# Final unit of the output projection: last token block finished by a hand-ordered tail, with the final norm's weight applied early

A Trainium2 kernel in Tile, reviewed for correctness before it was run.

## The reference

~~~python
import jax, jax.numpy as jnp
from jax import lax
import numpy as np
D_MODEL = 1024
BATCH = 1
SEQ = 1024
DEPTH = 1
DEC_BATCH = 1
DEC_SEQ = 32
PAST_LEN = 512
CHUNK = 64
CONV_W = 4
D_LRU = D_MODEL
LRU_HEADS = 8
LRU_BLOCK = D_LRU // LRU_HEADS
LRU_C = 8.0
D_SSD = D_MODEL
SSD_HEADS = 16
SSD_HEAD_DIM = D_SSD // SSD_HEADS
SSD_GROUPS = 2
SSD_HPG = SSD_HEADS // SSD_GROUPS
SSD_STATE = 128
D_XBC = D_SSD + 2 * SSD_GROUPS * SSD_STATE
D_MIX = D_LRU + D_SSD
IN_COLS = 2 * D_LRU + D_XBC + D_SSD + SSD_HEADS
EPS = 1e-6
kernel_name = "hawk_ssd_parallel_streaming_encoder_step"
def rmsnorm(x, g):
    xf = x.astype(jnp.float32)
    y = xf * lax.rsqrt(jnp.mean(xf * xf, axis=-1, keepdims=True) + EPS)
    return (y * g.astype(jnp.float32)).astype(x.dtype)
def causal_conv(u, buf, w, b):
    L = u.shape[1]
    ext = jnp.concatenate([buf.astype(u.dtype), u], axis=1)
    out = b + sum(ext[:, k:k + L] * w[k] for k in range(CONV_W))
    return out, ext[:, L:]
def block_diag(u, w, b):
    Bsz, L, _ = u.shape
    uh = u.reshape(Bsz, L, LRU_HEADS, LRU_BLOCK)
    return jnp.einsum('blhi,hij->blhj', uh, w).reshape(Bsz, L, D_LRU) + b
def rg_lru(u, h0, w_a, b_a, w_x, b_x, lam, start):
    L = u.shape[1]
    uf = u.astype(jnp.float32)
    r = jax.nn.sigmoid(block_diag(uf, w_a.astype(jnp.float32), b_a.astype(jnp.float32)))
    i = jax.nn.sigmoid(block_diag(uf, w_x.astype(jnp.float32), b_x.astype(jnp.float32)))
    log_a = -LRU_C * r * jax.nn.softplus(-lam.astype(jnp.float32))
    a = jnp.exp(log_a)
    mult = jnp.sqrt(-jnp.expm1(2.0 * log_a))
    reset = (start + jnp.arange(L)) == 0
    mult = jnp.where(reset[None, :, None], 1.0, mult)
    bv = mult * (i * uf)
    bv = bv.at[:, 0].add(a[:, 0] * h0.astype(jnp.float32))
    def combine(p, q):
        return p[0] * q[0], q[0] * p[1] + q[1]
    _, h = lax.associative_scan(combine, (a, bv), axis=1)
    return h, h[:, -1]
def segsum(x):
    T = x.shape[-1]
    xr = jnp.broadcast_to(x[..., :, None], x.shape + (T,))
    xr = jnp.where(jnp.tril(jnp.ones((T, T), bool), -1), xr, 0.0)
    s = jnp.cumsum(xr, axis=-2)
    return jnp.where(jnp.tril(jnp.ones((T, T), bool)), s, -jnp.inf)
def ssd_scan(x, dA, Bm, Cm, s0, q):
    b_, l = x.shape[:2]
    c = l // q
    x = x.reshape(b_, c, q, SSD_GROUPS, SSD_HPG, SSD_HEAD_DIM)
    Bm = Bm.reshape(b_, c, q, SSD_GROUPS, SSD_STATE)
    Cm = Cm.reshape(b_, c, q, SSD_GROUPS, SSD_STATE)
    A = dA.reshape(b_, c, q, SSD_GROUPS, SSD_HPG).transpose(0, 3, 4, 1, 2)
    A_cs = jnp.cumsum(A, axis=-1)
    Lm = jnp.exp(segsum(A))
    CB = jnp.einsum('bclgn,bcsgn->bcgls', Cm, Bm)
    y_diag = jnp.einsum('bcgls,bgkcls,bcsgkp->bclgkp', CB, Lm, x)
    decay_states = jnp.exp(A_cs[..., -1:] - A_cs)
    states = jnp.einsum('bcsgn,bgkcs,bcsgkp->bcgkpn', Bm, decay_states, x)
    states = jnp.concatenate([s0[:, None], states], axis=1)
    chunk_A = jnp.pad(A_cs[..., -1], ((0, 0), (0, 0), (0, 0), (1, 0)))
    decay_chunk = jnp.exp(segsum(chunk_A))
    new_states = jnp.einsum('bgkzc,bcgkpn->bzgkpn', decay_chunk, states)
    start_states, final = new_states[:, :-1], new_states[:, -1]
    y_off = jnp.einsum('bclgn,bcgkpn,bgkcl->bclgkp', Cm, start_states, jnp.exp(A_cs))
    y = (y_diag + y_off).reshape(b_, l, SSD_GROUPS, SSD_HPG, SSD_HEAD_DIM)
    return y, final
def mixer_layer(x, c, buf_lru, h_lru, buf_ssd, s_ssd, start, q, p):
    Bsz, L, _ = x.shape
    mod = jax.nn.silu(c) @ p['w_ada'] + p['b_ada']
    shift, scale, gate = jnp.split(mod, 3, axis=-1)
    hn = rmsnorm(x, p['norm_g']) * (1.0 + scale[:, None]) + shift[:, None]
    proj = hn @ p['w_in']
    lru_x, lru_g, xbc, z, dt_raw = jnp.split(
        proj, [D_LRU, 2 * D_LRU, 2 * D_LRU + D_XBC, 2 * D_LRU + D_XBC + D_SSD], axis=-1)
    u, new_buf_lru = causal_conv(lru_x, buf_lru, p['lru_conv_w'], p['lru_conv_b'])
    h, new_h = rg_lru(u, h_lru, p['lru_w_a'], p['lru_b_a'], p['lru_w_x'], p['lru_b_x'],
                      p['lru_lambda'], start)
    y_lru = h.astype(x.dtype) * jax.nn.silu(lru_g)
    xbc_c, new_buf_ssd = causal_conv(xbc, buf_ssd, p['ssd_conv_w'], p['ssd_conv_b'])
    xbc_c = jax.nn.silu(xbc_c).astype(jnp.float32)
    xs, Bm, Cm = jnp.split(xbc_c, [D_SSD, D_SSD + SSD_GROUPS * SSD_STATE], axis=-1)
    xs = xs.reshape(Bsz, L, SSD_GROUPS, SSD_HPG, SSD_HEAD_DIM)
    Bm = Bm.reshape(Bsz, L, SSD_GROUPS, SSD_STATE)
    Cm = Cm.reshape(Bsz, L, SSD_GROUPS, SSD_STATE)
    dt = jax.nn.softplus(dt_raw.astype(jnp.float32) + p['ssd_dt_bias'].astype(jnp.float32))
    dt = dt.reshape(Bsz, L, SSD_GROUPS, SSD_HPG)
    A = -jnp.exp(p['ssd_a_log'].astype(jnp.float32)).reshape(SSD_GROUPS, SSD_HPG)
    y, new_s = ssd_scan(xs * dt[..., None], dt * A, Bm, Cm, s_ssd.astype(jnp.float32), q)
    y = y + p['ssd_d'].astype(jnp.float32).reshape(SSD_GROUPS, SSD_HPG)[:, :, None] * xs
    yz = y.reshape(Bsz, L, D_SSD) * jax.nn.silu(z.astype(jnp.float32))
    yz = yz.reshape(Bsz, L, SSD_GROUPS, D_SSD // SSD_GROUPS)
    y_ssd = rmsnorm(yz, p['ssd_norm_g'].reshape(SSD_GROUPS, D_SSD // SSD_GROUPS))
    y_ssd = y_ssd.reshape(Bsz, L, D_SSD).astype(x.dtype)
    mix = jnp.concatenate([y_lru, y_ssd], axis=-1) @ p['w_out']
    out = x + gate[:, None] * mix
    return (out, new_buf_lru, new_h.astype(x.dtype), new_buf_ssd, new_s.astype(x.dtype))
def setup_inputs(seed: int = 0) -> dict:
    key = jax.random.key(seed)
    ks = jax.random.split(key, 32)
    nrm = lambda k, s, sc: jax.random.normal(k, s, jnp.float32) * sc
    a0 = jax.random.uniform(ks[20], (DEPTH, D_LRU), jnp.float32, 0.9, 0.999)
    dt0 = jnp.exp(jax.random.uniform(ks[21], (DEPTH, SSD_HEADS), jnp.float32,
                                     np.log(1e-3), np.log(1e-1)))
    return {
        'x_prompt': nrm(ks[0], (BATCH, SEQ, D_MODEL), 1.0),
        'x_sample': nrm(ks[1], (DEC_BATCH, DEC_SEQ, D_MODEL), 1.0),
        'c_prompt': nrm(ks[2], (BATCH, D_MODEL), 1.0),
        'c_sample': nrm(ks[3], (DEC_BATCH, D_MODEL), 1.0),
        'state_lru_conv': nrm(ks[4], (DEPTH, DEC_BATCH, CONV_W - 1, D_LRU), 1.0),
        'state_lru_h': nrm(ks[5], (DEPTH, DEC_BATCH, D_LRU), 1.0),
        'state_ssd_conv': nrm(ks[6], (DEPTH, DEC_BATCH, CONV_W - 1, D_XBC), 1.0),
        'state_ssd': nrm(ks[7], (DEPTH, DEC_BATCH, SSD_GROUPS, SSD_HPG, SSD_HEAD_DIM, SSD_STATE), 0.1),
        'norm_g': 1.0 + nrm(ks[8], (DEPTH, D_MODEL), 0.02),
        'w_ada': nrm(ks[9], (DEPTH, D_MODEL, 3 * D_MODEL), 0.5 * D_MODEL ** -0.5),
        'b_ada': nrm(ks[10], (DEPTH, 3 * D_MODEL), 0.01),
        'w_in': nrm(ks[11], (DEPTH, D_MODEL, IN_COLS), D_MODEL ** -0.5),
        'lru_conv_w': nrm(ks[12], (DEPTH, CONV_W, D_LRU), CONV_W ** -0.5),
        'lru_conv_b': nrm(ks[13], (DEPTH, D_LRU), 0.01),
        'lru_w_a': nrm(ks[14], (DEPTH, LRU_HEADS, LRU_BLOCK, LRU_BLOCK), LRU_BLOCK ** -0.5),
        'lru_b_a': nrm(ks[15], (DEPTH, D_LRU), 0.01),
        'lru_w_x': nrm(ks[16], (DEPTH, LRU_HEADS, LRU_BLOCK, LRU_BLOCK), LRU_BLOCK ** -0.5),
        'lru_b_x': nrm(ks[17], (DEPTH, D_LRU), 0.01),
        'lru_lambda': jnp.log(a0) - jnp.log1p(-a0),
        'ssd_conv_w': nrm(ks[18], (DEPTH, CONV_W, D_XBC), CONV_W ** -0.5),
        'ssd_conv_b': nrm(ks[19], (DEPTH, D_XBC), 0.01),
        'ssd_dt_bias': dt0 + jnp.log(-jnp.expm1(-dt0)),
        'ssd_a_log': jnp.log(jax.random.uniform(ks[22], (DEPTH, SSD_HEADS), jnp.float32, 1.0, 16.0)),
        'ssd_d': 1.0 + nrm(ks[23], (DEPTH, SSD_HEADS), 0.1),
        'ssd_norm_g': 1.0 + nrm(ks[24], (DEPTH, D_SSD), 0.02),
        'w_out': nrm(ks[25], (DEPTH, D_MIX, D_MODEL), D_MIX ** -0.5),
        'final_norm_g': 1.0 + nrm(ks[26], (D_MODEL,), 0.02),
    }
def reference(x_prompt, x_sample, c_prompt, c_sample, state_lru_conv, state_lru_h,
              state_ssd_conv, state_ssd, norm_g, w_ada, b_ada, w_in, lru_conv_w, lru_conv_b,
              lru_w_a, lru_b_a, lru_w_x, lru_b_x, lru_lambda, ssd_conv_w, ssd_conv_b,
              ssd_dt_bias, ssd_a_log, ssd_d, ssd_norm_g, w_out, final_norm_g):
    xp, xs = x_prompt, x_sample
    bp = xp.shape[0]
    lc_p, lh_p, sc_p, ss_p = [], [], [], []
    lc_s, lh_s, sc_s, ss_s = [], [], [], []
    for l in range(DEPTH):
        p = {'norm_g': norm_g[l], 'w_ada': w_ada[l], 'b_ada': b_ada[l], 'w_in': w_in[l],
             'lru_conv_w': lru_conv_w[l], 'lru_conv_b': lru_conv_b[l],
             'lru_w_a': lru_w_a[l], 'lru_b_a': lru_b_a[l], 'lru_w_x': lru_w_x[l],
             'lru_b_x': lru_b_x[l], 'lru_lambda': lru_lambda[l],
             'ssd_conv_w': ssd_conv_w[l], 'ssd_conv_b': ssd_conv_b[l],
             'ssd_dt_bias': ssd_dt_bias[l], 'ssd_a_log': ssd_a_log[l], 'ssd_d': ssd_d[l],
             'ssd_norm_g': ssd_norm_g[l], 'w_out': w_out[l]}
        xp, a1, a2, a3, a4 = mixer_layer(
            xp, c_prompt,
            jnp.zeros((bp, CONV_W - 1, D_LRU), xp.dtype), jnp.zeros((bp, D_LRU), xp.dtype),
            jnp.zeros((bp, CONV_W - 1, D_XBC), xp.dtype),
            jnp.zeros((bp, SSD_GROUPS, SSD_HPG, SSD_HEAD_DIM, SSD_STATE), xp.dtype),
            0, CHUNK, p)
        xs, b1, b2, b3, b4 = mixer_layer(
            xs, c_sample, state_lru_conv[l], state_lru_h[l], state_ssd_conv[l], state_ssd[l],
            PAST_LEN, xs.shape[1], p)
        lc_p.append(a1); lh_p.append(a2); sc_p.append(a3); ss_p.append(a4)
        lc_s.append(b1); lh_s.append(b2); sc_s.append(b3); ss_s.append(b4)
    y_prompt = rmsnorm(xp, final_norm_g)
    y_sample = rmsnorm(xs, final_norm_g)
    return (y_prompt, y_sample,
            jnp.stack(lc_p), jnp.stack(lh_p), jnp.stack(sc_p), jnp.stack(ss_p),
            jnp.stack(lc_s), jnp.stack(lh_s), jnp.stack(sc_s), jnp.stack(ss_s))
_drawn_inputs = setup_inputs
def setup_inputs(seed=0):
    import zlib
    import numpy as np
    out = dict(_drawn_inputs(seed))
    spreads = {}
    factors = {'lru_b_a': 26.518,
     'lru_b_x': 8.0,
     'ssd_conv_b': 3.297,
     'ssd_d': 8.0,
     'ssd_norm_g': 27.243,
     'final_norm_g': 7.664}
    for name, (base, spread) in spreads.items():
        noise = np.random.default_rng([zlib.crc32(name.encode()), seed]).standard_normal(out[name].shape)
        drawn = base * np.exp(spread * noise) if base else spread * noise
        out[name] = __import__('jax').numpy.asarray(drawn.astype(out[name].dtype))
    for name, factor in factors.items():
        out[name] = (out[name] * factor).astype(out[name].dtype)
    return out
~~~

## The kernel before

This version passed the check below.

Parts that the change does not touch are left out, as marked.

~~~python
from contextlib import ExitStack
import concourse.bass as bass
import concourse.tile as tile
from concourse import mybir
from concourse._compat import with_exitstack
from concourse.masks import make_identity
F32 = mybir.dt.float32
F32R = mybir.dt.float32r
AF = mybir.ActivationFunctionType
OP = mybir.AluOpType
D = 1024
T = 1024
TS = 32
KT = 8
Q = 128
NCH = 8
TW = 1060
S0 = 1028
RAW = TW + 3
EPS = 1e-6
BLK = ((0, 384), (384, 384), (768, 290))
OBLK = ((0, 352), (352, 384), (736, 324))
OW = 384
P_NG, P_BADA, P_LCW, P_LCB = 0, 8, 32, 64
P_BA, P_BX, P_LAM = 72, 80, 88
P_SCW, P_SCB, P_SD, P_SNG, P_FG = 96, 144, 156, 164, 172
P_LH, P_LCS, P_SCS = 180, 188, 212
P_DTB, P_ALOG = 248, 264
NPAR = 280
FIRST = (24, 25, 26)
LOADS = "x00 x02 x04 x06 w s w s w s x10 x14 s d s s s x20 x24 s".split()
PROG = (
# ... lines 33 to 47 left out
def encoder_step(ctx: ExitStack, tc: tile.TileContext, a, o):
    nc = tc.nc
    PS = bass.MemoryType.PSUM
    left = tc.using_default_side("left")
    ctx.enter_context(left)
    const = ctx.enter_context(tc.tile_pool(name="const", bufs=1))
    wpool = ctx.enter_context(tc.tile_pool(name="wpool", bufs=2))
    psum = ctx.enter_context(tc.tile_pool(name="psum", bufs=4, space=PS))
    dram = ctx.enter_context(tc.tile_pool(name="dram", bufs=1, space=bass.MemoryType.DRAM))
    dma = nc.sync.dma_start
    def pbank(shape, name, tag="g"):
        return psum.tile(shape, F32, name=name, tag=tag)
    cT = const.tile([128, KT, 2], F32, name="cT")
    par = const.tile([128, NPAR], F32, name="par")
    def pc(base, i=0, n=1):
        return par[:, base + i:base + i + n]
    ident = const.tile([128, 128], F32, name="ident")
    ones = const.tile([128, 160], F32, name="ones")
    eps = const.tile([128, 1], F32, name="eps")
    ge = const.tile([128, 128], F32, name="ge")
    sel = const.tile([128, 32], F32, name="sel")
    def fetch_unit(src):
        raw = wpool.tile([128, KT, 128], F32, name="wraw", tag="wraw", bufs=3)
        dma(raw, src)
        return raw
    def split_unit(raw, eng=nc.vector):
        hi = wpool.tile([128, KT, 128], F32R, name="whi", tag="whi", bufs=3)
        nc.scalar.copy(hi, raw)
        lo = wpool.tile([128, KT, 128], F32R, name="wlo", tag="wlo", bufs=3)
# ... lines 77 to 80 left out
    sc = const.tile([128, KT, 32], F32, name="sc")
    Acol = const.tile([128, KT, 2], F32, name="Acol")
    gate = const.tile([128, KT, 2], F32, name="gate")
    b1 = const.tile([128, KT], F32, name="b1")
# ... lines 85 to 96 left out
    def chunks(n):
        return [(c, t, min(128, n - t)) for c, t in enumerate(range(0, n, 128))]
    def token_rstd(rs, acc, n, name):
        ps = pbank([128, 4], name)
        for c, t, L in chunks(n):
            nc.tensor.matmul(ps[0:L, c:c + 1], lhsT=acc[:, t:t + L], rhs=ones[:, 0:1], start=True, stop=True)
        f = n // 128
        for (c0, c1, L) in ((0, f, 128), (f, f + 1, n % 128)):
            if L:
                nc.scalar.activation(rs[0:L, c0:c1], ps[0:L, c0:c1], AF.Sqrt, scale=1.0 / D, bias=eps[0:L])
                nc.vector.reciprocal(rs[0:L, c0:c1], rs[0:L, c0:c1])
    def spread(rs, n, name):
        bc = pbank([128, n], name)
        for c, t, L in chunks(n):
# ... lines 111 to 113 left out
    with tc.using_default_side("right"):
        rpool = ctx.enter_context(tc.tile_pool(name="rpool", bufs=1))
    hpool = ctx.enter_context(tc.tile_pool(name="hpool", bufs=1))
    hb = [hpool.tile([128, KT, 2, n], F32R, name=f"hb{b}", tag=f"hb{b}") for b, (_, n) in enumerate(BLK)]
    cpool_cm = tc.tile_pool(name="cpool", bufs=1)
    cpool = cpool_cm.__enter__()
    st_cm = tc.tile_pool(name="startup", bufs=1)
    st = st_cm.__enter__()
    XB = ((0, 384), (384, 384), (768, 288))
    xin, xsq, xcol, xbc = {}, {}, {}, {}
    def load_x(b, k):
        c0, n = XB[b]
        if k == 0:
            xin[b] = st.tile([128, KT, n], F32, name=f"x{b}", tag="x", bufs=2)
        k1 = k + (4 if b else 2)
        return dma(xin[b][:, k:k1, :], a["xh"][:, k:k1, c0:c0 + n])
    def square_x(b, k):
        n = XB[b][1]
        if k == 0:
            xsq[b, 0] = st.tile([128, 2, 384], F32, name="xacc", tag="xacc", bufs=2)[:, :, 0:n]
        else:
            xsq[b, k] = cpool.tile([128, 2, 384], F32, name="xsq", tag="u", bufs=2)[:, :, 0:n]
# ... lines 136 to 149 left out
    def root_x(b):
        xcol[b] = st.tile([128, 4], F32, name="xrs", tag="xrs", bufs=2)
# ... lines 152 to 184 left out
    EV = {0: ((0, 384, 0, 0),), 1: ((0, 384, 384, 0),), 2: ((0, 256, 768, 0), (256, 288, S0, 1))}
    def shift_bias(banks):
        sb = wpool.tile([128, 2], F32, name="sb", tag="sb", bufs=3)
        nc.vector.tensor_copy(sb, banks[2][:, 288:290])
        return sb
    def evacuate(dst, off, func, banks, P, order, sb=None):
        sb = sb or shift_bias(banks)
        for b in order:
            for (s, e, d, w) in EV[b]:
                nc.scalar.activation(dst[0:P, off + d:off + d + e - s], banks[b][0:P, s:e], func,
                                     bias=sb[0:P, w:w + 1])
    def project(w, order=(2, 0, 1), banks=None):
        banks = dict(banks or {})
        for b in order:
# ... lines 199 to 202 left out
    cso = const.tile([128, 20, 2, 3], F32, name="cso")
    wdt = st.tile([128, KT, 16], F32, name="wdt")
    wdp = st.tile([128, KT, 32], F32, name="wdp")
    wda = st.tile([128, 2, KT, 32], F32, name="wda")
    dtp = st.tile([128, TW], F32, name="dtp")
    dsb = st.tile([128, 2], F32, name="dsb")
    root = st.tile([128, 1], F32, name="root")
    shift = st.tile([128, KT, 2], F32, name="shift")
# ... lines 211 to 227 left out
    def raw_tile(unit, state, tag="raw"):
        raw = cpool.tile([128, RAW], F32, name="raw", tag=tag, bufs=2 if tag == "raw" else 1)
# ... lines 230 to 238 left out
    E = mybir.EngineType
    with tc.manual_schedule(engines={E.SP, E.PE, E.Activation, E.DVE, E.Pool}):
# ... lines 241 to 260 left out
        def load_next():
            t = left_loads[0]
            if t == "s":
# ... lines 264 to 266 left out
                sraw.append(st.tile([128, 2, KT, 128], F32, name="sraw", tag="sraw", bufs=3))
# ... lines 268 to 296 left out
        for t in PROG:
# ... lines 298 to 325 left out
            elif c == "H":
                hi = wpool.tile([128, KT, 128], F32R, name="whi", tag="whi", bufs=3)
                nc.scalar.copy(hi, ws[n])
                spares.append(hi)
            elif c == "L":
                lo = wpool.tile([128, KT, 128], F32R, name="wlo", tag="wlo", bufs=3)
# ... lines 332 to 342 left out
            elif c == "o":
                g = n // KT
                if rows[g] is None:
                    rows[g] = st.tile([128, D], F32, name=("srow", "hrow")[g], tag="row", bufs=1)
# ... lines 347 to 380 left out
    dtv = const.tile([128, 9, 16], F32, name="dtv")
# ... lines 382 to 389 left out
    dt_tm = const.tile([128, 9, 16], F32, name="dt_tm")
    w_tm = const.tile([128, 9, 16], F32, name="w_tm")
    dec_bc = const.tile([128, 10, 16], F32, name="dec_bc")
    sp8 = const.tile([128, 8], F32, name="sp8")
    sp8n = const.tile([128, 8], F32, name="sp8n")
    sp16n = const.tile([128, 8], F32, name="sp16n")
    dA_d = dram.tile([16, TW], F32, name="dA_d")
    E_d = dram.tile([16, TW], F32, name="E_d")
# ... lines 398 to 406 left out
    def conv(raw, wcol, bcol):
        u = cpool.tile([128, TW], F32, name="u", tag="u", bufs=2)
# ... lines 409 to 414 left out
    ss_cm = tc.tile_pool(name="ssdc", bufs=1)
    st_cm.__exit__(None, None, None)
    scn = ss_cm.__enter__()
    CT = scn.tile([128, 2, TW], F32, name="CT")
    CBm = scn.tile([128, 2, TW], F32, name="CBm")
    B_tm = scn.tile([128, 2, 9, 128], F32, name="B_tm")
    mask = scn.tile([128, TW], F32, name="mask")
    nc.gpsimd.memset(mask, 1.0)
    nc.gpsimd.affine_select(out=mask[:, 0:T], in_=mask[:, 0:T], pattern=[[0, 8], [1, 128]],
                            compare_op=OP.is_gt, fill=0.0, base=0, channel_multiplier=-1)
    nc.gpsimd.affine_select(out=mask[:, S0:TW], in_=mask[:, S0:TW], pattern=[[1, 32]],
                            compare_op=OP.is_gt, fill=0.0, base=0, channel_multiplier=-1)
    nc.gpsimd.memset(CBm[:, :, T:TW], 0.0)
    yz_d = dram.tile([8, 128, TW], F32, name="yz_d")
    tw_cm = tc.tile_pool(name="ssdw", bufs=1)
    tw = tw_cm.__enter__()
    def softplus(buf, out, v, w):
        t1, t2, t3 = (buf[:, i * w:(i + 1) * w] for i in range(3))
        nc.scalar.activation(t1, v, AF.Abs)
        nc.scalar.activation(t1, t1, AF.Exp, scale=-1.0)
        nc.vector.tensor_scalar(t2, t1, 2.0, None, op0=OP.add)
        nc.vector.reciprocal(t2, t2)
        nc.vector.tensor_mul(t1, t1, t2)
        nc.vector.tensor_mul(t2, t1, t1)
        nc.vector.tensor_scalar(t3, t2, 1.0 / 17, 1.0 / 15, op0=OP.mult, op1=OP.add)
        for d in (13, 11, 9, 7, 5, 3, 1):
            nc.vector.tensor_mul(t3, t3, t2)
            nc.vector.tensor_scalar(t3, t3, 1.0 / d, None, op0=OP.add)
        nc.vector.scalar_tensor_tensor(t3, t1, 2.0, t3, op0=OP.mult, op1=OP.mult)
        nc.vector.scalar_tensor_tensor(out, v, 0.0, t3, op0=OP.max, op1=OP.add)
    def dt_chain():
        buf = tw.tile([128, TW], F32, name="dtbuf", tag="y", bufs=1)
        flat = [t.rearrange("p c h -> p (c h)") for t in (dt_tm, w_tm, dtv)]
        softplus(buf, flat[0], flat[2], 144)
        nega = buf[:, 0:16]
        nc.scalar.activation(nega, pc(P_ALOG, 0, 16), AF.Exp)
        nc.vector.tensor_scalar(nega, nega, -1.0, None, op0=OP.mult)
        dA = buf[:, 144:288]
        nc.vector.tensor_mul(dA.rearrange("p (c h) -> p c h", h=16), dt_tm, nega[:, None, :].to_broadcast([128, 9, 16]))
        ps = pbank([128, 2, 144], "cs")
        nc.tensor.matmul(ps[:, 0, :], lhsT=ge, rhs=dA, start=True, stop=True)
        nc.tensor.matmul(ps[:, 1, :], lhsT=ones[:, 0:128], rhs=dA, start=True, stop=True)
        Ee = buf[:, 288:432]
        cs = buf[:, 432:576]
# ... lines 459 to 466 left out
        rows = tw.tile([128, TW], F32, name="dtrows", tag="E", bufs=1)
        nc.gpsimd.memset(rows[:, 0:328], 0.0)
        for i, (t, dst) in enumerate(((dA, dA_d), (Ee, E_d))):
            o0 = 164 * i
            pt = pbank([128, 160], "dtT2")
            nc.tensor.transpose(pt[:, 0:128], t[:, 0:128], ident)
            nc.tensor.transpose(pt[0:16, 128:160], t[0:32, 128:144], ident[0:32, 0:32])
            nc.vector.tensor_copy(rows[:, o0:o0 + 128], pt[:, 0:128])
            nc.vector.tensor_copy(rows[0:16, o0 + 132:o0 + 164], pt[0:16, 128:160])
            for c in range(NCH):
                dma(dst[:, c * 128:(c + 1) * 128], rows[c * 16:(c + 1) * 16, o0:o0 + 128])
            dma(dst[:, T:TW], rows[0:16, o0 + 128:o0 + 164])
        lamn = tw.tile([128, 32], F32, name="lamn", tag="lamn", bufs=1)
        nc.vector.tensor_scalar(lamn[:, 0:8], pc(P_LAM, 0, 8), -1.0, None, op0=OP.mult)
        softplus(lamn[:, 8:32], sp8, lamn[:, 0:8], 8)
        nc.vector.tensor_scalar(sp8, sp8, 8.0, None, op0=OP.mult)
        nc.vector.tensor_scalar(sp8n, sp8, -1.0, None, op0=OP.mult)
        nc.vector.tensor_scalar(sp16n, sp8, -2.0, None, op0=OP.mult)
    def chunk_cols(c):
        return (c * Q, Q) if c < NCH else (S0, TS)
    BT = {}
    def b_post(g, raw):
        u = ssd_conv(raw, 8 + g)
        bt = tw.tile([128, TW], F32, name="bt", tag="M", bufs=2)
        nc.scalar.activation(bt, u, AF.Silu)
        BT[g] = bt
        for cs_ in (range(0, 4), range(4, 8), range(8, 9)):
            n = len(cs_)
            pt = pbank([128, n, 128], "bT")
            for i, c in enumerate(cs_):
                c0, L = chunk_cols(c)
                nc.tensor.transpose(pt[0:L, i, :], bt[:, c0:c0 + L], ident)
            nc.scalar.copy(B_tm[0:L, g, cs_[0]:cs_[0] + n, :], pt[0:L])
    def c_post(g, raw):
        u = ssd_conv(raw, 10 + g)
        nc.scalar.activation(CT[:, g, :], u, AF.Silu)
        for cs_ in (range(0, 4), range(4, 8), range(8, 9)):
            n = len(cs_)
            L = chunk_cols(cs_[0])[1]
            pt = pbank([128, n, L], "cb")
            for i, c in enumerate(cs_):
                c0, L = chunk_cols(c)
                nc.tensor.matmul(pt[0:L, i, :], lhsT=BT[g][:, c0:c0 + L], rhs=CT[:, g, c0:c0 + L],
                                 start=True, stop=True)
            c0 = chunk_cols(cs_[0])[0]
            dst = CBm[0:L, g, c0:c0 + n * L].rearrange("p (c l) -> p c l", l=L)
            nc.vector.tensor_mul(dst, pt[0:L], ge[0:L, None, 0:L].to_broadcast([L, n, L]))
    b_post(0, raws[0])
    with tc.issue_after(last[0].ins):
        banks = project(load_unit(a["w_in"][27]))
    b_post(1, raws[1])
# ... lines 518 to 522 left out
    def ssd_decay(j):
        E = tw.tile([128, TW], F32, name="E", tag="E", bufs=1)
        for h in range(2):
            dma(E[64 * h:64 * h + 64, :], E_d[2 * j + h:2 * j + h + 1, :].to_broadcast([64, TW]))
        Ms = []
        for h in range(2):
            M = tw.tile([128, TW], F32, name="M", tag="M", bufs=2)
            dma(M, dA_d[2 * j + h:2 * j + h + 1, :].to_broadcast([128, TW]))
            nc.vector.tensor_tensor_scan(M, M, mask, 0.0, op0=OP.add, op1=OP.mult)
            Ms.append(M)
        for M in Ms:
# ... lines 534 to 536 left out
    def ssd_tokens(j, xs):
        xdt = tw.tile([128, 9, 2, 64], F32, name="xdt", tag="xdt", bufs=1)
        xw = tw.tile([128, 9, 2, 64], F32, name="xw", tag="xw", bufs=1)
        for cs_ in batches:
            n = len(cs_)
            c0 = cs_[0]
            pt = pbank([128, n, 2, 64], "xsT")
            for i, c in enumerate(cs_):
                t0, L = chunk_cols(c)
                nc.tensor.transpose(pt[0:L, i].rearrange("p h q -> p (h q)"), xs[:, t0:t0 + L], ident)
            for (dst, tab) in ((xw, w_tm), (xdt, dt_tm)):
                nc.vector.tensor_mul(dst[0:L, c0:c0 + n], pt[0:L],
                                     tab[0:L, c0:c0 + n, 2 * j:2 * j + 2, None].to_broadcast([L, n, 2, 64]))
        return xdt, xw
    def ssd_states(j, xw):
        g = j // 4
        dS = tw.tile([128, 10, 128], F32, name="dS", tag="dS", bufs=1)
        dma(dS[:, 8, :], a["s_ssd"][j])
        for cs_ in batches:
            n = len(cs_)
            pd = pbank([128, n, 128], "dS")
            for i, c in enumerate(cs_):
                L = chunk_cols(c)[1]
                nc.tensor.matmul(pd[:, i, :], lhsT=B_tm[0:L, g, c, :],
                                 rhs=xw[0:L, c].rearrange("p h q -> p (h q)"), start=True, stop=True)
            for i, c in enumerate(cs_):
                if c == 0:
                    nc.scalar.copy(dS[:, 0, :], pd[:, 0, :])
                    continue
                e = c if c < 8 else 9
                for h in range(2):
                    hs = slice(64 * h, 64 * h + 64)
                    nc.vector.scalar_tensor_tensor(dS[:, e, hs], dS[:, e - 1, hs],
                                                   dec_bc[:, e, 2 * j + h:2 * j + h + 1], pd[:, i, hs],
                                                   op0=OP.mult, op1=OP.add)
        dma(o["new_ssd"][j], dS[:, 7:10:2, :])
        return dS
    def ssd_diag(j, xs, xdt, Ms):
        y = tw.tile([128, TW], F32, name="y", tag="y", bufs=1)
        nc.gpsimd.memset(y[:, T:S0], 0.0)
        for cs_ in batches:
            t0, L = chunk_cols(cs_[0])
            n = len(cs_)
            yd = pbank([128, n, L], "yd")
            for i, c in enumerate(cs_):
                c0, L = chunk_cols(c)
                for h in range(2):
                    nc.tensor.matmul(yd[64 * h:64 * h + 64, i, :], lhsT=xdt[0:L, c, h, :],
                                     rhs=Ms[h][0:L, c0:c0 + L], start=True, stop=True)
            sl = slice(t0, t0 + n * L)
            nc.vector.scalar_tensor_tensor(y[:, sl], xs[:, sl], pc(P_SD, j), yd.rearrange("p c l -> p (c l)"),
                                           op0=OP.mult, op1=OP.add)
        return y
    def ssd_off(j, y, stt, E):
        for cs_ in batches:
            prev = [c for c in cs_ if c > 0]
            t0, L = chunk_cols(prev[0])
            yo = pbank([128, len(prev), L], "yo")
            for i, c in enumerate(prev):
                c0, L = chunk_cols(c)
                e = c - 1 if c < 8 else 8
                nc.tensor.matmul(yo[:, i, :], lhsT=stt[:, e, :], rhs=CT[:, j // 4, c0:c0 + L], start=True, stop=True)
            sl = slice(t0, t0 + len(prev) * L)
            yf = yo.rearrange("p c l -> p (c l)")
            nc.vector.tensor_mul(yf, yf, E[:, sl])
            nc.vector.tensor_add(y[:, sl], y[:, sl], yf)
    def ssd_z(bz):
        zs = cpool.tile([128, TW], F32, name="zs", tag="zs", bufs=1)
        nc.gpsimd.memset(zs[:, T:S0], 0.0)
        evacuate(zs, 0, AF.Silu, bz, 128, (2, 0, 1))
        return zs
    def ssd_gate(j, y, zs):
        g = j // 4
        nc.vector.tensor_mul(y, y, zs)
        dma(yz_d[j], y)
        if j % 4 == 0:
            ssqs[g] = rpool.tile([128, TW], F32, name="ssq", tag="ssq", bufs=1)
            nc.scalar.activation(ssqs[g], y, AF.Square)
        else:
            nc.scalar.activation(zs, y, AF.Square)
            nc.vector.tensor_add(ssqs[g], ssqs[g], zs)
    rstd_d = dram.tile([2, TW], F32, name="rstd_d")
    def group_rstd(g):
        n = TW // 4
        ps = pbank([128, n], "gs")
        for i in range(4):
            nc.tensor.matmul(ps[32 * i:32 * i + 32, :], lhsT=ones[:, 0:32], rhs=ssqs[g][:, i * n:(i + 1) * n],
                             start=True, stop=True)
        r1 = cpool.tile([128, n], F32, name="r1", tag="zs", bufs=1)
        nc.scalar.activation(r1, ps, AF.Sqrt, scale=1.0 / 512, bias=eps)
        nc.vector.reciprocal(r1, r1)
        dma(rstd_d[g].rearrange("(i t) -> i t", t=n), r1.rearrange("(i p) t -> i p t", p=32)[:, 0, :])
    gate_rows = {}
    def gate_row(k):
        gate_rows[k] = wpool.tile([128, 128], F32, name="ada_row", tag="ada_row", bufs=2)
        nc.vector.tensor_copy(gate_rows[k], ada_unit(fetch_unit(a["w_ada"][16 + k])))
    def gate_column(k):
        pcol = ada_columns(gate_rows.pop(k), 1)
        nc.vector.tensor_scalar(gate[:, k, :], pcol[:, 0, :], pc(P_BADA, 16 + k), None, op0=OP.add)
    def ssd_x(j, raw):
        u = ssd_conv(raw, j)
        nc.scalar.activation(u, u, AF.Silu)
        return u
    def begin(w, banks, b):
        banks[b] = pbank([128, BLK[b][1]], f"pj{b}", tag="main")
        mm_block(banks[b], w, b)
    with tc.issue_after(last[0].ins):
        xs = ssd_x(0, ssd_raw(project(load_unit(a["w_in"][16])), 0))
        gate_row(0)
# ... lines 646 to 648 left out
    for j in range(8):
        y = ssd_diag(j, xs, xdt, Ms)
        wx = load_unit(a["w_in"][17 + j if j < 7 else 0])
        banks = {}
        begin(wx, banks, 2)
# ... lines 654 to 657 left out
        if j < 7:
            xs = ssd_x(j + 1, ssd_raw(banks, j + 1))
        else:
            bx = lru_raw(banks, 0)
        wz = load_unit(a["w_in"][28 + j])
# ... lines 663 to 675 left out
        ssd_gate(j, y, zs)
    tw_cm.__exit__(None, None, None)
    ss_cm.__exit__(None, None, None)
    with tc.using_default_side("right"):
        ypool = ctx.enter_context(tc.tile_pool(name="ypool", bufs=1))
        y_lru = ypool.tile([128, KT, TW], F32, name="y_lru")
    nh = const.tile([128, 2, 8], F32, name="nh")
    lr_cm = tc.tile_pool(name="lru", bufs=1)
    lr = lr_cm.__enter__()
    LB = ((0, 354), (354, 354), (708, 352))
    def lru_in(j, bx):
        u = conv(bx, lambda k: pc(P_LCW, 8 * k + j), pc(P_LCB, j))
        uh = lr.tile([128, TW], F32R, name="uh", tag="uh")
        nc.scalar.copy(uh, u)
        ul = lr.tile([128, TW], F32R, name="ul", tag="ul")
        nc.vector.tensor_sub(ul, u, uh.bitcast(F32))
        wg = lr.tile([128, 256], F32, name="wg", tag="wg", bufs=1)
        dma(wg, a["w_gates"][j])
        gh = lr.tile([128, 256], F32R, name="gh", tag="gh", bufs=1)
        nc.scalar.copy(gh, wg)
        gl = lr.tile([128, 256], F32R, name="gl", tag="gl", bufs=1)
        nc.vector.tensor_sub(gl, wg, gh.bitcast(F32))
        return u, uh, ul, gh, gl
    def lru_gates(j, u, uh, ul, gh, gl):
        r = lr.tile([128, TW], F32, name="r", tag="r")
        ig = lr.tile([128, TW], F32, name="ig", tag="ig")
        for (w0, dst, bcol) in ((0, r, pc(P_BA, j)), (128, ig, pc(P_BX, j))):
            for (c0, n) in LB:
                ps = pbank([128, n], "gt")
                nc.tensor.matmul(ps, lhsT=gh[:, w0:w0 + 128], rhs=uh[:, c0:c0 + n], start=True, stop=False)
                nc.tensor.matmul(ps, lhsT=gh[:, w0:w0 + 128], rhs=ul[:, c0:c0 + n], start=False, stop=False)
                nc.tensor.matmul(ps, lhsT=gl[:, w0:w0 + 128], rhs=uh[:, c0:c0 + n], start=False, stop=True)
                nc.scalar.activation(dst[:, c0:c0 + n], ps, AF.Sigmoid, bias=bcol)
        return r, ig
    def lru_decay(j, r):
        at = lr.tile([128, TW], F32, name="at", tag="at")
        nc.scalar.activation(at, r, AF.Exp, scale=sp8n[:, j:j + 1])
        a2 = lr.tile([128, TW], F32, name="a2", tag="a2")
        nc.scalar.activation(a2, r, AF.Exp, scale=sp16n[:, j:j + 1])
        nc.scalar.activation(r, r, AF.Tanh, scale=sp8[:, j:j + 1])
        nc.vector.scalar_tensor_tensor(r, a2, 1.0, r, op0=OP.add, op1=OP.mult)
        return at, a2
    def lru_scan(j, u, r, ig, at, h):
        nc.scalar.activation(r, r, AF.Sqrt)
        nc.vector.memset(r[:, 0:1], 1.0)
        nc.vector.tensor_mul(ig, ig, u)
        nc.vector.tensor_mul(ig, ig, r)
        nc.vector.tensor_tensor_scan(h[:, 0:S0], at[:, 0:S0], ig[:, 0:S0], 0.0, op0=OP.mult, op1=OP.add)
        nc.vector.tensor_tensor_scan(h[:, S0:TW], at[:, S0:TW], ig[:, S0:TW], pc(P_LH, j),
                                     op0=OP.mult, op1=OP.add)
        nc.gpsimd.tensor_copy(nh[:, 0, j:j + 1], h[:, 1023:1024])
        nc.gpsimd.tensor_copy(nh[:, 1, j:j + 1], h[:, 1059:1060])
        return h
    def lru_out(j, bg, h, sb=None):
        yj = y_lru[:, j, :]
        nc.gpsimd.memset(yj[:, T:S0], 0.0)
        evacuate(yj, 0, AF.Silu, bg, 128, (2, 0, 1), sb)
        nc.vector.tensor_mul(yj, yj, h)
    units = ([(0, d, 1) for d in range(KT)] + [(0, d, 0) for d in range(KT)]
             + [(b, d, h) for b in (1, 2) for d in range(KT) for h in (1, 0)])
    queue = [a["w_in"][u] for j in range(7) for u in (j + 1, j + 8)] + [a["w_in"][15]]
    queue += [a["w_out"][d, half] for (_, d, half) in units]
    split = {}
    def prefetch(i):
        if i < len(queue):
            split[i] = load_unit(queue[i])
    ins = lru_in(0, bx)
    with tc.manual_schedule(engines={mybir.EngineType.Activation}):
        prefetch(0)
        prefetch(1)
        for j in range(7):
# ... lines 747 to 751 left out
            if j == 1:
                group_rstd(1)
            bx = lru_raw(project(split.pop(2 * j)), j + 1)
            ins = lru_in(j + 1, bx)
            prefetch(2 * j + 3)
            lru_out(j, project(split.pop(2 * j + 1)), h)
    banks, parts, ots = {}, {}, {}
    OUT0 = 15
    def y_split(hi, lo, src):
        return nc.scalar.copy(hi, src), nc.vector.tensor_sub(lo, src, hi.bitcast(F32))
    def ssd_scales(b):
        rb = ypool.tile([128, 2, OW], F32, name="rb", tag="rb", bufs=1)
        c0, n = OBLK[b]
        for g in range(2):
            dma(rb[:, g, 0:n], rstd_d[g:g + 1, c0:c0 + n].to_broadcast([128, n]))
        return rb
    def ssd_load(b, k0, k1, rb, stage=None):
        c0, n = OBLK[b]
        if stage is None:
            stage = ypool.tile([128, 2, OW], F32, name="yz", tag="yz", bufs=2)
        dma(stage[:, 0:k1 - k0, 0:n], yz_d[k0:k1, :, c0:c0 + n].rearrange("k p t -> p k t"))
        srcs = []
        for k in range(k0, k1):
            src = stage[:, k - k0, 0:n]
            nc.vector.scalar_tensor_tensor(src, src, pc(P_SNG, k), rb[:, k // 4, 0:n], op0=OP.mult, op1=OP.mult)
            srcs.append((k, src))
        return srcs
    def ssd_split(b, srcs):
        for k, src in srcs:
            y_split(*parts[b, 1][k], src)
    def lru_split(b, k):
        c0, n = OBLK[b]
        return y_split(*parts[b, 0][k], y_lru[:, k, c0:c0 + n])
    def y_tile(b, half, pool, tag):
        t = pool.tile([128, KT, 2, OBLK[b][1]], F32R, name="yt", tag=tag, bufs=1)
        parts[b, half] = [(t[:, k, 0, :], t[:, k, 1, :]) for k in range(KT)]
    def prepare(b):
        y_tile(b, 1, hpool, f"hb{b}")
        rb = ssd_scales(b)
        y_tile(b, 0, op if b == 1 else hpool, "yl" if b == 1 else "hb0")
        for k in range(0, KT, 2):
            ssd_split(b, ssd_load(b, k, k + 2, rb))
            for i in range(2):
                lru_split(b, k + i)
    def out_mm(i):
        b, d, half = units[i]
        if half == 1:
            banks[b, d] = pbank([128, OBLK[b][1]], "mix", tag="g" if b == 0 and 1 <= d < 5 else "main")
        w, ps = split.pop(OUT0 + i), banks[b, d]
        for k, (yh, yl) in enumerate(parts[b, half]):
            nc.tensor.matmul(ps, lhsT=w[0][:, k, :], rhs=yh, start=(half == 1 and k == 0), stop=False)
            nc.tensor.matmul(ps, lhsT=w[0][:, k, :], rhs=yl, start=False, stop=False)
            nc.tensor.matmul(ps, lhsT=w[1][:, k, :], rhs=yh, start=False, stop=(half == 0 and k == KT - 1))
    def out_post(i):
        b, d, half = units[i]
        if half == 1:
            return
        c0, n = OBLK[b]
        if d == 0:
            scr = rpool.tile([128, TW], F32, name="scr", tag="ssq", bufs=1)
            ots[b] = (op.tile([128, KT, OW], F32, name="ot", tag="ot", bufs=1), scr[:, 0:n], scr[:, OW:OW + n])
        ot, acc, rs = ots[b]
        ps = banks.pop((b, d))
        xr = op.tile([128, OW], F32, name="xr", tag="xr", bufs=2)
        dma(xr[:, 0:n], a["xT"][d * 128:(d + 1) * 128, c0:c0 + n])
        m = min(n, S0 - c0)
        for (s, e, w) in ((0, m, 0), (m, n, 1)):
            if s < e:
                nc.vector.scalar_tensor_tensor(ot[:, d, s:e], ps[:, s:e], gate[:, d, w:w + 1], xr[:, s:e],
                                               op0=OP.mult, op1=OP.add)
        if d == 0:
            nc.scalar.activation(acc, ot[:, d, 0:n], AF.Square)
        else:
            sq = op.tile([128, OW], F32, name="osq", tag="osq", bufs=1)
            nc.scalar.activation(sq[:, 0:n], ot[:, d, 0:n], AF.Square)
            nc.vector.tensor_add(acc, acc, sq[:, 0:n])
        if d < KT - 1:
            return
        if b == len(OBLK) - 1:
            token_rstd(rs, acc, n, "fs")
            rs = spread(rs, n, "fb")
        else:
            ps = pbank([128, n], "fs")
            nc.tensor.matmul(ps, lhsT=ones[:, 0:128], rhs=acc, start=True, stop=True)
            nc.scalar.activation(rs, ps, AF.Sqrt, scale=1.0 / D, bias=eps)
            nc.vector.reciprocal(rs, rs)
        yv = o["yT"].rearrange("(k p) t -> p k t", p=128)
        for d in range(0, KT, 2):
            for i in (d, d + 1):
                nc.vector.scalar_tensor_tensor(ot[:, i, 0:n], ot[:, i, 0:n], pc(P_FG, i), rs, op0=OP.mult, op1=OP.mult)
            dma(yv[:, d:d + 2, c0:c0 + n], ot[:, d:d + 2, 0:n])
    with tc.manual_schedule(engines={mybir.EngineType.Activation, mybir.EngineType.DVE}):
        prefetch(OUT0 + 1)
        gates = lru_gates(7, *ins)
        bg = project(split.pop(14))
        slots = []
        for (pool, tag, bufs) in ((cpool, "raw", 2), (cpool, "raw", 2), (cpool, "zs", 1), (cpool, "u", 2),
                                  (lr, "uh", 1), (lr, "ul", 1)):
            slots.append(pool.tile([128, 3, OBLK[0][1]], F32R, name="y0", tag=tag, bufs=bufs))
        his = [slots[i][:, q, :] for i in (3, 4, 5) for q in range(3)]
        parts[0, 1] = [(his[k], slots[k // 3][:, k % 3, :]) for k in range(KT)]
        rb = ssd_scales(0)
        stage = rpool.tile([128, 3, OBLK[0][1]], F32, name="y0s", tag="ssq", bufs=1)
        srcs = ssd_load(0, 0, 3, rb, stage) + ssd_load(0, 3, 5, rb) + ssd_load(0, 5, 7, rb)
        ssd_split(0, srcs)
        ssd_split(0, ssd_load(0, 7, 8, rb))
        prefetch(OUT0 + 2)
        decay = lru_decay(7, gates[0])
        prefetch(OUT0 + 3)
        sb = shift_bias(bg)
        h = lru_scan(7, ins[0], *gates, *decay)
        prefetch(OUT0 + 4)
        for i in range(KT):
            out_mm(i)
            if i == 0:
                lru_out(7, bg, h, sb)
                y_tile(0, 0, hpool, "hb0")
            if 1 <= i < 5:
                if i < 4:
                    prefetch(OUT0 + i + 4)
                for k in (2 * i - 2, 2 * i - 1):
                    last = lru_split(0, k)
    dma(o["new_conv"], cso)
    dma(o["new_h"], nh)
    lr_cm.__exit__(None, None, None)
    cpool_cm.__exit__(None, None, None)
    op = ctx.enter_context(tc.tile_pool(name="outp", bufs=1))
    for i in range(KT, len(units)):
        b, d, half = units[i]
        if i == KT:
            with tc.issue_after(last[0].ins), tc.issue_after(last[1].ins):
                prepare(1)
        elif i == 2 * KT:
            prepare(2)
        prefetch(OUT0 + i)
        out_mm(i)
        out_post(i)
_TC = {"schedule_with_timeline_sim": True}
def _lay_out(i):
    import numpy as np
    f = {k: np.asarray(v) for k, v in i.items()}
    a = {}
    def cols(v):
        return v.reshape(-1, 128).T
    def units(w):
        k, n = w.shape
        return w.reshape(k // 1024, 8, 128, n // 128, 128).transpose(3, 0, 2, 1, 4)
    a["cT"] = np.stack([f["c_prompt"][0].reshape(8, 128).T, f["c_sample"][0].reshape(8, 128).T], axis=-1)
    a["par"] = np.concatenate(
        [cols(f["norm_g"][0]), cols(f["b_ada"][0])]
        + [cols(f["lru_conv_w"][0, k]) for k in range(4)]
        + [cols(f[n][0]) for n in ("lru_conv_b", "lru_b_a", "lru_b_x", "lru_lambda")]
        + [cols(f["ssd_conv_w"][0, k]) for k in range(4)]
        + [cols(f["ssd_conv_b"][0]), cols(np.repeat(f["ssd_d"][0], 64)), cols(f["ssd_norm_g"][0]),
           cols(f["final_norm_g"]), cols(f["state_lru_h"][0, 0])]
        + [f["state_lru_conv"][0, 0].reshape(3, 8, 128).transpose(2, 1, 0).reshape(128, 24),
           f["state_ssd_conv"][0, 0].reshape(3, 12, 128).transpose(2, 1, 0).reshape(128, 36),
           np.tile(f["ssd_dt_bias"], (128, 1)), np.tile(f["ssd_a_log"], (128, 1))], axis=1)
    a["xh"] = np.concatenate([f["x_prompt"][0], f["x_sample"][0]]).reshape(1056, 8, 128).transpose(2, 1, 0)
    xT = np.zeros((1024, TW), f["x_prompt"].dtype)
    xT[:, 0:T] = f["x_prompt"][0].T
    xT[:, S0:TW] = f["x_sample"][0].T
    a["xT"] = xT
    a["w_ada"] = units(f["w_ada"][0])[:, 0]
    a["w_in"] = units(f["w_in"][0][:, 0:4608])[:, 0]
    a["w_dt"] = f["w_in"][0][:, 4608:4624].reshape(8, 128, 16).transpose(1, 0, 2)
    a["w_out"] = units(f["w_out"][0])
    a["w_gates"] = np.concatenate([f["lru_w_a"][0], f["lru_w_x"][0]], axis=-1)
    a["s_ssd"] = f["state_ssd"][0, 0].reshape(8, 128, 128).transpose(0, 2, 1)
    return {k: np.ascontiguousarray(v) for k, v in a.items()}
_OUTS = {"yT": (1024, TW), "new_ssd": (8, 128, 2, 128), "new_conv": (128, 20, 2, 3), "new_h": (128, 2, 8)}
def _unpack(r):
    import numpy as np
    yT, ns, ncv, nh = r["yT"], r["new_ssd"], r["new_conv"], r["new_h"]
    def c(v):
        return np.ascontiguousarray(v)
    out = [c(yT[:, 0:T].T)[None], c(yT[:, S0:TW].T)[None]]
    for s in range(2):
        lc = ncv[:, 0:8, s, :].transpose(2, 1, 0).reshape(1, 1, 3, 1024)
        lh = nh[:, s, :].T.reshape(1, 1, 1024)
        sc = ncv[:, 8:20, s, :].transpose(2, 1, 0).reshape(1, 1, 3, 1536)
        sn = ns[:, :, s, :].transpose(0, 2, 1).reshape(1, 1, 2, 8, 64, 128)
        out += [c(lc), c(lh), c(sc), c(sn)]
    return tuple(out)
def kernel(**inputs):
    import numpy as _np
    import concourse.bacc as _bacc
    import concourse.tile as _tile
    from concourse import mybir as _mybir
    from concourse.bass_utils import run_bass_kernel_spmd as _run
    nc = _bacc.Bacc("TRN2", target_bir_lowering=False, num_devices=1)
    arrays, a, o = {}, {}, {}
    for name, v in _lay_out(inputs).items():
        arrays[f"in_{name}_dram"] = v
        a[name] = nc.dram_tensor(f"in_{name}_dram", v.shape, _mybir.dt.from_np(v.dtype), kind="ExternalInput").ap()
    for name, shape in _OUTS.items():
        o[name] = nc.dram_tensor(f"out_{name}_dram", shape, F32, kind="ExternalOutput").ap()
    with _tile.TileContext(nc, **_TC) as tc:
        encoder_step(tc, a, o)
    r = _run(nc, [arrays], core_ids=[0])
    return _unpack({name: _np.asarray(r.results[0][f"out_{name}_dram"]) for name in _OUTS})
~~~

## The change

The change shortens the end of the kernel, where the last 128 output rows of the last token block must be projected, gated, normalised and stored with nothing left to overlap. The last unit's 324 tokens are cut into 196 and 128, so that statistics, scaling and stores of the first part run under the second part's matmuls. The final norm's per-row weight is folded into `ot` on the Scalar engine as each row block of this last token block is produced. One multiply by the broadcast reciprocal root then remains before each store. PE, Activation and DVE follow a written order over the tail.

~~~diff
--- before.py
+++ after.py
@@ -824,23 +824,88 @@
         else:
             sq = op.tile([128, OW], F32, name="osq", tag="osq", bufs=1)
             nc.scalar.activation(sq[:, 0:n], ot[:, d, 0:n], AF.Square)
             nc.vector.tensor_add(acc, acc, sq[:, 0:n])
+        if b == len(OBLK) - 1:
+            nc.scalar.activation(ot[:, d, 0:n], ot[:, d, 0:n], AF.Copy, scale=pc(P_FG, d))
         if d < KT - 1:
             return
-        if b == len(OBLK) - 1:
-            token_rstd(rs, acc, n, "fs")
-            rs = spread(rs, n, "fb")
-        else:
-            ps = pbank([128, n], "fs")
-            nc.tensor.matmul(ps, lhsT=ones[:, 0:128], rhs=acc, start=True, stop=True)
-            nc.scalar.activation(rs, ps, AF.Sqrt, scale=1.0 / D, bias=eps)
-            nc.vector.reciprocal(rs, rs)
+        ps = pbank([128, n], "fs")
+        nc.tensor.matmul(ps, lhsT=ones[:, 0:128], rhs=acc, start=True, stop=True)
+        nc.scalar.activation(rs, ps, AF.Sqrt, scale=1.0 / D, bias=eps)
+        nc.vector.reciprocal(rs, rs)
         yv = o["yT"].rearrange("(k p) t -> p k t", p=128)
         for d in range(0, KT, 2):
             for i in (d, d + 1):
                 nc.vector.scalar_tensor_tensor(ot[:, i, 0:n], ot[:, i, 0:n], pc(P_FG, i), rs, op0=OP.mult, op1=OP.mult)
             dma(yv[:, d:d + 2, c0:c0 + n], ot[:, d:d + 2, 0:n])
+    def out_end():
+        b, d, _ = units[-1]
+        c0, n = OBLK[b]
+        NA, L = 196, 98
+        m = S0 - c0
+        ot, acc, rs = ots[b]
+        w = [split.pop(OUT0 + len(units) - 1 - half) for half in range(2)]
+        pa, pb = pbank([128, NA], "mix", tag="main"), pbank([128, n - NA], "mix", tag="main")
+        xr = op.tile([128, OW], F32, name="xr", tag="xr", bufs=2)
+        dma(xr[:, 0:n], a["xT"][d * 128:(d + 1) * 128, c0:c0 + n])
+        sq = op.tile([128, OW], F32, name="osq", tag="osq", bufs=1)
+        yv = o["yT"].rearrange("(k p) t -> p k t", p=128)
+        def products(ps, s, e, half, k0=0, k1=KT):
+            for k in range(k0, k1):
+                yh, yl = parts[b, half][k]
+                hi, lo = w[half]
+                nc.tensor.matmul(ps, lhsT=hi[:, k, :], rhs=yh[:, s:e], start=(half == 1 and k == 0), stop=False)
+                nc.tensor.matmul(ps, lhsT=hi[:, k, :], rhs=yl[:, s:e], start=False, stop=False)
+                nc.tensor.matmul(ps, lhsT=lo[:, k, :], rhs=yh[:, s:e], start=False, stop=(half == 0 and k == KT - 1))
+        def gated(ps, s, e, cond, c):
+            nc.vector.scalar_tensor_tensor(ot[:, d, s:e], ps[:, s - c:e - c], gate[:, d, cond:cond + 1], xr[:, s:e],
+                                           op0=OP.mult, op1=OP.add)
+        def scaled(s, e):
+            nc.scalar.activation(ot[:, d, s:e], ot[:, d, s:e], AF.Copy, scale=pc(P_FG, d))
+        def root(r, f):
+            nc.scalar.activation(r, f, AF.Sqrt, scale=1.0 / D, bias=eps[0:r.shape[0]])
+        def spread_end(bc, r, L):
+            for c in range(r.shape[1]):
+                nc.tensor.matmul(bc[:, c * L:(c + 1) * L], lhsT=r[:, c:c + 1].to_broadcast([L, 128]),
+                                 rhs=ident[0:L, 0:L], start=True, stop=True)
+        def store(bc, s, e, k):
+            nc.vector.tensor_mul(ot[:, k:k + 4, s:e], ot[:, k:k + 4, s:e],
+                                 bc[:, None, :].to_broadcast([128, 4, e - s]))
+            dma(yv[:, k:k + 4, c0 + s:c0 + e], ot[:, k:k + 4, s:e])
+        products(pa, 0, NA, 1)
+        products(pa, 0, NA, 0)
+        gated(pa, 0, NA, 0, 0)
+        nc.scalar.activation(sq[:, 0:NA], ot[:, d, 0:NA], AF.Square)
+        scaled(0, NA)
+        nc.vector.tensor_add(acc[:, 0:NA], acc[:, 0:NA], sq[:, 0:NA])
+        products(pb, NA, n, 1)
+        fa = pbank([128, 2], "fs")
+        for c in range(2):
+            nc.tensor.matmul(fa[0:L, c:c + 1], lhsT=acc[:, c * L:(c + 1) * L], rhs=ones[:, 0:1], start=True, stop=True)
+        ra = rs[0:L, 0:2]
+        root(ra, fa[0:L, 0:2])
+        nc.vector.reciprocal(ra, ra)
+        products(pb, NA, n, 0, 0, 4)
+        ba = pbank([128, NA], "fb")
+        spread_end(ba, ra, L)
+        products(pb, NA, n, 0, 4, KT)
+        fb = pbank([128, 1], "fs")
+        nc.tensor.matmul(fb, lhsT=acc[:, NA:n], rhs=ones[:, 0:1], start=True, stop=False)
+        store(ba, 0, NA, 0)
+        gated(pb, NA, m, 0, NA)
+        gated(pb, m, n, 1, NA)
+        nc.scalar.activation(sq[:, NA:n], ot[:, d, NA:n], AF.Square)
+        scaled(NA, n)
+        nc.tensor.matmul(fb, lhsT=sq[:, NA:n], rhs=ones[:, 0:1], start=False, stop=True)
+        store(ba, 0, NA, 4)
+        rb = rs[:, NA:NA + 1]
+        root(rb, fb)
+        nc.vector.reciprocal(rb, rb)
+        bb = pbank([128, n - NA], "fb")
+        spread_end(bb, rb, n - NA)
+        store(bb, NA, n, 0)
+        store(bb, NA, n, 4)
     with tc.manual_schedule(engines={mybir.EngineType.Activation, mybir.EngineType.DVE}):
         prefetch(OUT0 + 1)
         gates = lru_gates(7, *ins)
         bg = project(split.pop(14))
@@ -883,10 +948,13 @@
                 prepare(1)
         elif i == 2 * KT:
             prepare(2)
         prefetch(OUT0 + i)
-        out_mm(i)
-        out_post(i)
+        if i < len(units) - 2:
+            out_mm(i)
+            out_post(i)
+    with tc.manual_schedule(engines={mybir.EngineType.PE, mybir.EngineType.Activation, mybir.EngineType.DVE}):
+        out_end()
 _TC = {"schedule_with_timeline_sim": True}
 def _lay_out(i):
     import numpy as np
     f = {k: np.asarray(v) for k, v in i.items()}
~~~

## The check

The check is the build for the chip, then a run in the instruction-level simulator with its race detector on. The run must end, and the outputs must be finite and agree with the reference within bounds. The ways it can end:

A. it passes
B. a data race: two accesses to the same memory (SBUF, PSUM or DRAM) that nothing orders, a PSUM bank conflict among them
C. a semaphore race: a wait that different increments can meet, or an increment or clear that is not ordered with a wait and can change what the wait sees
D. deadlock or hang: instructions wait on each other for ever, whether the build finds the cycle, the simulator stops, or the run times out
E. NaN or inf turns up in an output or on the way
F. wrong values: finite, but they differ from the reference by more than the check allows
G. a read of memory that was never written or still holds another tile's data, or an access out of bounds
H. the build refuses the kernel: no space, an operand or instruction that the hardware rules do not allow, or a check of the builder such as low-precision accumulation
I. the chip stops the program with an error

## The review, before the run

**Loop bounds and weights.** `units` has 8 + 8 + 32 = 48 entries, and the last two are (2,7,1) and (2,7,0). The loop still prefetches units 8 to 47 but skips `out_mm` and `out_post` for 46 and 47. `split.pop(OUT0 + len(units) - 1 - half)` gives entry 47 for half 0 and entry 46 for half 1, which matches `w[half]`. `whi` and `wlo` have three slots, enough for units 45, 46 and 47. `out_post` never reaches d = 7 with b = 2, so the shared closing code, which multiplies by `P_FG`, cannot apply the weight twice.

**Indices.** `OBLK[2]` is (736, 324), so `m` = 292, `NA` = 196 = 2·98, and the rest is 128.
- `gated(pb, NA, m, 0, NA)` reads pb columns 0:96, and `gated(pb, m, n, 1, NA)` reads 96:128.
- The four stores cover k 0:4 and 4:8 over 0:196 and 196:324, so all of the block's output is written once.
- F32R moving widths are 196 and 128, both even, inside the 324-wide `yt` tiles.

**Statistics.** `acc` holds d = 0..6 on entry.
- Part A adds `sq[:, 0:NA]` into `acc`, then reduces two groups of 98 tokens into `fa[0:98, 0:2]`.
- Part B leaves `acc[:, NA:n]` alone and adds row 7 in PSUM: `fb` takes `acc` with `start=True, stop=False`, then `sq[:, NA:n]` with `start=False, stop=True`. Row 7 is counted once in each part.
- Both Squares come before `scaled` on the same data. `out_post` likewise squares before its new Copy, so the sums use unweighted values.
- `spread_end` gives `bc[p, c*L+t] = r[t, c]`, the inverse of how `fa` is laid out.

**PSUM.** Tag `main` has four slots. `pa` and `pb` take two, and the evacuated d = 5 and d = 6 banks are the only neighbours. Tag `g` has four slots for `fa`, `ba`, `fb` and `bb`, so none is reused within the tail.

The `pb` group stays open while `fa` and `ba` receive `start=True` matmuls. Each tile is padded to its own bank, and the Trainium skill's PSUM page limits the clearing of written bits to the bank being written. Two `start=True` columns in `fa`, and two ranges in `ba`, share a bank, but neither range accumulates and the data stays. No matmul lies between the two into `fb`. No DVE instruction takes two PSUM inputs.

**Order and deadlock.** The per-engine orders are:
- PE: pa, pb half 1, fa, pb half 0 (k 0:4), ba, pb rest, fb first, fb second, bb.
- Activation: square A, scale A, root A, square B, scale B, root B.
- DVE: gate A, add, reciprocal, store, gate B twice, store, reciprocal, stores.

Every cross-engine edge goes forward in program order, so fixing three queues closes no cycle. `osq` has one slot, and its d = 6 user ends with the add into `acc` that precedes this code. `xr` has two slots, and its load is on SP, outside the fixed order.

**Races on `ot`.** DMA reads of columns 0:196 overlap no later write. The B part writes 196:324 only, and a coarser dependency tracker would only add waits. Tile orders each in-place multiply before its DMA.

**Uninitialised reads.** Only `rs[0:98, 0:2]` and `rs[:, 196:197]` of the `rs` area are used, each written by `root` first. The `sq` ranges read are the ranges written. `xT` holds zeros in the gap at 288:292, and `y`, `zs` and `yj` are memset to zero there, so the root there is of eps.

**Space.** Every tile reuses an existing tag at no larger size.

**Least trusted place.** `AF.Copy` with `scale=pc(P_FG, d)` uses a per-partition pointer scale, and the visible code has no other such Copy. The Trainium skill's ScalarE page allows a [128,1] pointer scale and lists a plain copy among what the engine runs. No bias is passed, so it should build and multiply correctly. Next is `manual_schedule` with PE at the end, but the startup section already uses it with PE.

**Numerics.** Weighting before the root factor changes only the rounding order in fp32.

A 0.90, B 0.02, C 0.01, D 0.02, E 0.01, F 0.02, G 0.01, H 0.01, I 0.00

Forecast: A

## The result

The version passed the check. It also gave the right result on a Trainium2 chip.

## Which parts matter

Each of these was run through the same check:

- the change without its part at lines 828 to 837 (from `if d < KT - 1:`) of the kernel before: gave wrong values ("output 0 (1, 1024, 1024): relative error 4.354e-01 (under 2e-2 is asked for); farthest at (0, 862, 770): 10.716684341430664 for 80.47811126708984 / output 1 (1, 32, 1024): relative error 8.105e-01 (under 2e-2 is asked for); farthest at (0, 23, 197): 7.261244297027588 for 56.708885192871094 / output 2 (1, 1, 3, 1024): relative error 4.276e-07 (under 2e-2 is asked for); farthest at (0, 0, 1, 1001): -2.528496503829956 for -2.528498411178589")
- the change without its part at lines 887 to 888 (from `out_mm(i)`) of the kernel before: gave wrong values ("output 0 (1, 1024, 1024): relative error 3.540e+00 (under 2e-2 is asked for); farthest at (0, 862, 770): 604.3582763671875 for 80.47811126708984 / output 1 (1, 32, 1024): relative error 6.669e+00 (under 2e-2 is asked for); farthest at (0, 23, 197): 442.8880920410156 for 56.708885192871094 / output 2 (1, 1, 3, 1024): relative error 4.276e-07 (under 2e-2 is asked for); farthest at (0, 0, 1, 1001): -2.528496503829956 for -2.528498411178589")

## Why

**The final weight is applied exactly once.** Three places must agree. In `out_post`, `nc.scalar.activation(ot[:, d, 0:n], ot[:, d, 0:n], AF.Copy, scale=pc(P_FG, d))` weights rows d = 0..6 of the last token block. In `out_end`, `scaled` weights d = 7. The old closing loop, which multiplies by `pc(P_FG, i)`, must not run for this block, and `if i < len(units) - 2:` keeps it away.

Both left-out runs land on this agreement:
- Without the part at lines 828 to 837, the first element comes out as 10.716684 for 80.478111, low by a factor of 7.51. The second, 7.261244 for 56.708885, is low by 7.81. `final_norm_g` is drawn near 1 and multiplied by 7.664, so this is one missing weight. The sizes fit too: output 1 lies wholly in this block, and seven of eight row groups short by that factor give sqrt(7/8) · 0.87 = 0.81, against 0.8105 printed.
- Without the part at lines 887 to 888, the same two elements come out high by 7.51 and 7.81, the weight applied twice. With every row wrong, output 1 should be off by about 6.66; 6.669 is printed. For output 0, 288 of 1024 tokens give about 3.53; 3.540 is printed.

That the first run dropped the Copy, and the second the call of `out_end` as well, is inferred from these numbers. Had `out_end` still been called after `out_mm` popped entries 46 and 47, `split.pop` would have found nothing.

**Sums use unweighted values.** In each path the Square is issued on Activation before the in-place Copy of the same data. Reversed, weighted values would enter the mean square and the root would be wrong (not run).

**Row 7 is counted once.** Part A adds `sq[:, 0:NA]` into `acc` before `fa` reads it. Part B leaves `acc[:, NA:n]` alone and adds `sq[:, NA:n]` in PSUM with `start=False, stop=True`. With `start=True` there, the sum of rows 0 to 6 would be lost (not run).

**Open groups keep their bits.** `pb` stays open while `fa` and `ba` receive `start=True` matmuls. On trn2 such a matmul clears written bits only in its own bank, and every PSUM tile is padded to one. Packing `fa` into the bank of `pb` would make the later products overwrite the partial sum (not run).

**Columns line up.** `ps[:, s - c:e - c]` with c = 196 maps block columns 196:324 to `pb` columns 0:128, and the split at `m` = 292 gives sample tokens their own gate. `NA` = 2 · 98 matches the two columns of `fa` and the `c * L` offsets in `spread_end`. Without the shift, the first part-B read would start at column 196 of a 128-column tile (not run).

**Order.** PE, Activation and DVE follow the written order, and each value is produced, and each reused slot released, earlier in the code than it is needed, so fixing three queues closes no cycle. No store meets a later write of the rows and columns of `ot` that it reads.

**Not settled.** No run isolates the column split, the `fb` group, the bank separation or the manual order. They are covered together, by the whole version passing the check and its chip run, not one by one. Nothing shown says whether the tail became faster.

## On a chip

The version also gave the right result on a Trainium2 chip, so for that run nothing in the values is left open. The check counts a PSUM bank conflict among the races it looks for. By the Trainium skill's page "PSUM — Partial Sum Buffer", the hardware does not stall when two engines meet in one bank and quadrant but raises an error and mostly gives wrong data. Nothing shown tells how often the chip run was repeated or how long it took.

## The review in hindsight

The forecast was right. A step that the runs bear out is the sentence that `out_post` "never reaches d = 7 with b = 2, so the shared closing code, which multiplies by `P_FG`, cannot apply the weight twice". The second left-out run shows the fault that sentence rules out, high by one weight at the same elements where the first run is low by one.

The check of what enters the sums, "Both Squares come before `scaled` on the same data", and the count of row 7 in `fb` closed two other ways to a finite wrong result.

One weakness is of emphasis. The review gave its least trust to whether `AF.Copy` with a pointer scale builds and multiplies correctly. The tighter dependence was between that Copy and the guard on the last two units, because the run without the Copy in `out_post`, and the run without the guard and the call of `out_end`, both gave finite wrong values. The review had the guard, but stated only the double-weight side and did not say that rows 0 to 6 rely on the new Copy in `out_post`, since `store` no longer carries the weight.

## What to carry to other kernels

When a per-row factor moves from a closing step to an earlier one, list every path that can touch the data and count how often the factor is applied on each, for every block and row group. Both left-out runs failed this count, one with no application on row groups 0 to 6 and one with two on every row group, and both were finite. Dividing the wrong value by the expected one at the worst element can point to such a fault: here the quotient has the size of the factor in one run and of its inverse in the other.
